# Conformer LayerNorm statistics moved into the first gate quarter, with their buffers relocated over dead storage

A Trainium2 kernel in raw Bass, reviewed for correctness before it was run.

## The reference

~~~python
import jax, jax.numpy as jnp
from jax import lax
import numpy as np
D_MODEL = 1024
BATCH = 1
SEQ = 512
DEPTH = 1
DEC_BATCH = 8
DEC_SEQ = 4
PAST_LEN = 4096
PAGE_SIZE = 128
W_MIX = 512
N_BRANCH = 4
RG_BLOCKS = 8
RG_BLOCK = W_MIX // RG_BLOCKS
RG_CONV = 4
RG_C = 8.0
CONF_CONV = 31
POOL_WINDOWS = (2, 4, 8, 16)
POOL_GROUPS = len(POOL_WINDOWS)
POOL_GW = W_MIX // POOL_GROUPS
POOL_BUF = max(POOL_WINDOWS) - 1
SC_CONV = 3
D_FF = -(-8 * D_MODEL // (3 * 256)) * 256
IN_COLS = 8 * W_MIX + N_BRANCH * D_MODEL
ALPHA = (2 * DEPTH) ** 0.25
BETA = (8 * DEPTH) ** -0.25
LN_EPS = 1e-5
kernel_name = "hybrid_rglru_conformer_pool_shortconv_decode_step"
def layer_norm(x, g, b):
    xf = x.astype(jnp.float32)
    mu = jnp.mean(xf, axis=-1, keepdims=True)
    var = jnp.mean(jnp.square(xf - mu), axis=-1, keepdims=True)
    y = (xf - mu) * lax.rsqrt(var + LN_EPS) * g.astype(jnp.float32) + b.astype(jnp.float32)
    return y.astype(x.dtype)
def causal_dwconv(buf, x, w):
    xp = jnp.concatenate([buf.astype(x.dtype), x], axis=1)
    y = lax.conv_general_dilated(xp, w[:, None, :].astype(x.dtype), window_strides=(1,), padding="VALID",
                                 dimension_numbers=("NWC", "WIO", "NWC"), feature_group_count=x.shape[-1])
    return y, xp[:, -(w.shape[0] - 1):]
def rg_lru(x, h0, w_a, b_a, w_x, b_x, lam):
    bsz, t = x.shape[0], x.shape[1]
    xb = x.reshape(bsz, t, RG_BLOCKS, RG_BLOCK)
    r = jax.nn.sigmoid(jnp.einsum('btnc,ncd->btnd', xb, w_a).reshape(bsz, t, W_MIX) + b_a)
    i = jax.nn.sigmoid(jnp.einsum('btnc,ncd->btnd', xb, w_x).reshape(bsz, t, W_MIX) + b_x)
    log_a = -RG_C * r.astype(jnp.float32) * jax.nn.softplus(-lam.astype(jnp.float32))
    a = jnp.exp(log_a)
    mult = jnp.sqrt(-jnp.expm1(2.0 * log_a))
    b = mult * (i * x).astype(jnp.float32)
    b = b.at[:, 0].add(a[:, 0] * h0.astype(jnp.float32))
    def combine(left, right):
        return (left[0] * right[0], right[0] * left[1] + right[1])
    _, h = lax.associative_scan(combine, (a, b), axis=1)
    return h.astype(x.dtype), h[:, -1].astype(x.dtype)
def pool_mixer(buf, c, start, pool_w, pool_scale):
    bsz, t = c.shape[0], c.shape[1]
    p = jnp.concatenate([buf.astype(c.dtype), c], axis=1).astype(jnp.float32)
    cs = jnp.concatenate([jnp.zeros_like(p[:, :1]), jnp.cumsum(p, axis=1)], axis=1)
    pos = start + jnp.arange(t)
    outs = []
    for g, w in enumerate(POOL_WINDOWS):
        sl = slice(g * POOL_GW, (g + 1) * POOL_GW)
        hi = cs[:, POOL_BUF + 1:POOL_BUF + 1 + t, sl]
        lo = cs[:, POOL_BUF + 1 - w:POOL_BUF + 1 - w + t, sl]
        cnt = jnp.minimum(w, pos + 1).astype(jnp.float32)[None, :, None]
        outs.append((hi - lo) / cnt - p[:, POOL_BUF:, sl])
    m = jnp.concatenate(outs, axis=-1).astype(c.dtype).reshape(bsz, t, POOL_GROUPS, POOL_GW)
    y = jnp.einsum('btgc,gcd->btgd', m, pool_w).reshape(bsz, t, W_MIX) * pool_scale
    return y, p[:, -POOL_BUF:].astype(c.dtype)
def run_layer(x, h0, rg_buf, cf_buf, pool_buf, sc_buf, start,
              w_in, rg_conv_w, rg_conv_b, rg_w_a, rg_b_a, rg_w_x, rg_b_x, rg_lambda,
              cf_conv_w, cf_conv_b, cf_ln_g, cf_ln_b, pool_w, pool_scale, sc_conv_w,
              w_branch, w_out, ln1_g, ln1_b, w_ff_gate, w_ff_up, w_ff_down, ln2_g, ln2_b):
    z = x @ w_in
    a_x, a_gate, b_val, b_gate, c_in, d_b, d_c, d_h, gates = jnp.split(
        z, [W_MIX * k for k in range(1, 9)], axis=-1)
    a_conv, rg_buf_new = causal_dwconv(rg_buf, a_x, rg_conv_w)
    a_h, h_new = rg_lru(a_conv + rg_conv_b, h0, rg_w_a, rg_b_a, rg_w_x, rg_b_x, rg_lambda)
    y_a = a_h * jax.nn.gelu(a_gate)
    glu = b_val * jax.nn.sigmoid(b_gate)
    b_conv, cf_buf_new = causal_dwconv(cf_buf, glu, cf_conv_w)
    y_b = jax.nn.silu(layer_norm(b_conv + cf_conv_b, cf_ln_g, cf_ln_b))
    y_c, pool_buf_new = pool_mixer(pool_buf, c_in, start, pool_w, pool_scale)
    sc_conv, sc_buf_new = causal_dwconv(sc_buf, d_c * d_h, sc_conv_w)
    y_d = d_b * sc_conv
    gate_parts = jnp.split(gates, N_BRANCH, axis=-1)
    branches = (y_a, y_b, y_c, y_d)
    merged = jax.nn.sigmoid(gate_parts[0]) * (branches[0] @ w_branch[0])
    for n in range(1, N_BRANCH):
        merged = merged + jax.nn.sigmoid(gate_parts[n]) * (branches[n] @ w_branch[n])
    x = layer_norm(ALPHA * x + merged @ w_out, ln1_g, ln1_b)
    f = (jax.nn.silu(x @ w_ff_gate) * (x @ w_ff_up)) @ w_ff_down
    x = layer_norm(ALPHA * x + f, ln2_g, ln2_b)
    return x, h_new, rg_buf_new, cf_buf_new, pool_buf_new, sc_buf_new
def setup_inputs(seed: int = 0) -> dict:
    key = jax.random.key(seed)
    ks = iter(jax.random.split(key, 40))
    nrm = lambda shape, s: jax.random.normal(next(ks), shape, jnp.float32) * s
    u = jax.random.uniform(next(ks), (DEPTH, W_MIX), jnp.float32, 0.9, 0.999)
    a_base = u ** (1.0 / RG_C)
    rg_lambda = jnp.log(a_base) - jnp.log1p(-a_base)
    return {
        "x_prompt": nrm((BATCH, SEQ, D_MODEL), 1.0),
        "x_sample": nrm((DEC_BATCH, DEC_SEQ, D_MODEL), 1.0),
        "state_rglru_h": nrm((DEPTH, DEC_BATCH, W_MIX), 0.5),
        "state_rglru_conv": nrm((DEPTH, DEC_BATCH, RG_CONV - 1, W_MIX), 1.0),
        "state_conformer_conv": nrm((DEPTH, DEC_BATCH, CONF_CONV - 1, W_MIX), 0.5),
        "state_pool": nrm((DEPTH, DEC_BATCH, POOL_BUF, W_MIX), 1.0),
        "state_shortconv": nrm((DEPTH, DEC_BATCH, SC_CONV - 1, W_MIX), 1.0),
        "w_in": nrm((DEPTH, D_MODEL, IN_COLS), D_MODEL ** -0.5),
        "rg_conv_w": nrm((DEPTH, RG_CONV, W_MIX), RG_CONV ** -0.5),
        "rg_conv_b": nrm((DEPTH, W_MIX), 0.01),
        "rg_w_a": nrm((DEPTH, RG_BLOCKS, RG_BLOCK, RG_BLOCK), RG_BLOCK ** -0.5),
        "rg_b_a": nrm((DEPTH, W_MIX), 0.01),
        "rg_w_x": nrm((DEPTH, RG_BLOCKS, RG_BLOCK, RG_BLOCK), RG_BLOCK ** -0.5),
        "rg_b_x": nrm((DEPTH, W_MIX), 0.01),
        "rg_lambda": rg_lambda,
        "cf_conv_w": nrm((DEPTH, CONF_CONV, W_MIX), CONF_CONV ** -0.5),
        "cf_conv_b": nrm((DEPTH, W_MIX), 0.01),
        "cf_ln_g": 1.0 + nrm((DEPTH, W_MIX), 0.02),
        "cf_ln_b": nrm((DEPTH, W_MIX), 0.02),
        "pool_w": nrm((DEPTH, POOL_GROUPS, POOL_GW, POOL_GW), POOL_GW ** -0.5),
        "pool_scale": 1.0 + nrm((DEPTH, W_MIX), 0.1),
        "sc_conv_w": nrm((DEPTH, SC_CONV, W_MIX), SC_CONV ** -0.5),
        "w_branch": nrm((DEPTH, N_BRANCH, W_MIX, D_MODEL), BETA * W_MIX ** -0.5),
        "w_out": nrm((DEPTH, D_MODEL, D_MODEL), BETA * D_MODEL ** -0.5),
        "ln1_g": 1.0 + nrm((DEPTH, D_MODEL), 0.02),
        "ln1_b": nrm((DEPTH, D_MODEL), 0.02),
        "w_ff_gate": nrm((DEPTH, D_MODEL, D_FF), D_MODEL ** -0.5),
        "w_ff_up": nrm((DEPTH, D_MODEL, D_FF), D_MODEL ** -0.5),
        "w_ff_down": nrm((DEPTH, D_FF, D_MODEL), BETA * D_FF ** -0.5),
        "ln2_g": 1.0 + nrm((DEPTH, D_MODEL), 0.02),
        "ln2_b": nrm((DEPTH, D_MODEL), 0.02),
    }
def reference(x_prompt, x_sample, state_rglru_h, state_rglru_conv, state_conformer_conv, state_pool,
              state_shortconv, w_in, rg_conv_w, rg_conv_b, rg_w_a, rg_b_a, rg_w_x, rg_b_x, rg_lambda,
              cf_conv_w, cf_conv_b, cf_ln_g, cf_ln_b, pool_w, pool_scale, sc_conv_w, w_branch, w_out,
              ln1_g, ln1_b, w_ff_gate, w_ff_up, w_ff_down, ln2_g, ln2_b):
    weights = (w_in, rg_conv_w, rg_conv_b, rg_w_a, rg_b_a, rg_w_x, rg_b_x, rg_lambda,
               cf_conv_w, cf_conv_b, cf_ln_g, cf_ln_b, pool_w, pool_scale, sc_conv_w,
               w_branch, w_out, ln1_g, ln1_b, w_ff_gate, w_ff_up, w_ff_down, ln2_g, ln2_b)
    bp = x_prompt.shape[0]
    dt = x_prompt.dtype
    yp, ys = x_prompt, x_sample
    p_new = [[] for _ in range(5)]
    s_new = [[] for _ in range(5)]
    for l in range(DEPTH):
        wl = [w[l] for w in weights]
        zero_states = (jnp.zeros((bp, W_MIX), dt),
                       jnp.zeros((bp, RG_CONV - 1, W_MIX), dt),
                       jnp.zeros((bp, CONF_CONV - 1, W_MIX), dt),
                       jnp.zeros((bp, POOL_BUF, W_MIX), dt),
                       jnp.zeros((bp, SC_CONV - 1, W_MIX), dt))
        outp = run_layer(yp, *zero_states, 0, *wl)
        outs = run_layer(ys, state_rglru_h[l], state_rglru_conv[l], state_conformer_conv[l],
                         state_pool[l], state_shortconv[l], PAST_LEN, *wl)
        yp, ys = outp[0], outs[0]
        for k in range(5):
            p_new[k].append(outp[k + 1])
            s_new[k].append(outs[k + 1])
    p_h, p_rgc, p_cf, p_pool, p_sc = [jnp.stack(v, axis=0) for v in p_new]
    s_h, s_rgc, s_cf, s_pool, s_sc = [jnp.stack(v, axis=0) for v in s_new]
    return (yp, ys, p_h, p_rgc, p_cf, p_pool, p_sc, s_h, s_rgc, s_cf, s_pool, s_sc)
_drawn_inputs = setup_inputs
def setup_inputs(seed=0):
    import zlib
    import numpy as np
    out = dict(_drawn_inputs(seed))
    spreads = {}
    factors = {'rg_b_a': 26.544,
     'rg_b_x': 8.0,
     'cf_conv_b': 8.0,
     'cf_ln_g': 31.464,
     'cf_ln_b': 31.41,
     'pool_scale': 4.102,
     'ln1_g': 2.74,
     'ln1_b': 2.691,
     'ln2_g': 8.537,
     'ln2_b': 8.088}
    for name, (base, spread) in spreads.items():
        noise = np.random.default_rng([zlib.crc32(name.encode()), seed]).standard_normal(out[name].shape)
        drawn = base * np.exp(spread * noise) if base else spread * noise
        out[name] = __import__('jax').numpy.asarray(drawn.astype(out[name].dtype))
    for name, factor in factors.items():
        out[name] = (out[name] * factor).astype(out[name].dtype)
    return out
~~~

## The kernel before

This version passed the check below.

Parts that the change does not touch are left out, as marked.

~~~python
from contextlib import ExitStack
import concourse.bass as bass
from concourse import mybir
F32 = mybir.dt.float32
F32R = mybir.dt.float32r
ALU = mybir.AluOpType
ACT = mybir.ActivationFunctionType
ds = bass.ds
P = 128
D = 1024
W = 512
SEQ = 512
B, T = 8, 4
NT = SEQ + B * T
HALF = NT // 2
FF = 2816
KD, KW, KF = D // P, W // P, FF // P
RING = 4
RG_TAPS, CF_TAPS, SC_TAPS, POOL_BUF = 4, 31, 3, 15
ALPHA = 2.0 ** 0.25
EPS = 1e-5
A_X, A_GATE, B_VAL, B_GATE, C_IN, D_B, D_C, D_H = range(8)
IN_ORDER = (B_VAL, B_GATE, D_C, D_H, D_B, C_IN, A_X, A_GATE)
GATE_COL = 8 * W
BRANCH_ORDER = (3, 2, 0, 1)
U_MIX = KW * 8
U_OUT = U_MIX + 4 * 2 * KD
U_FF = U_OUT + KD
QUADS = KF - 2
U_DOWN = U_FF + 4
LANDED_Q = U_FF // RING + 1
DOWN_SPLIT = (8, 8, KF - 16)
U_END = U_DOWN + 3 * KD
T_FF = U_OUT // 2
T_DOWN = T_FF + 2
M_CONV, M_SC, M_H = 0, B * (RG_TAPS - 1), B * (RG_TAPS - 1) + B * (SC_TAPS - 1)
V_RGW = M_H + B
V_RGB, V_BA, V_BX, V_LAM = V_RGW + 4, V_RGW + 5, V_RGW + 6, V_RGW + 7
V_CFW = V_RGW + 8
V_CFB = V_CFW + CF_TAPS
V_CFG, V_CFLB, V_PSC = V_CFB + 1, V_CFB + 2, V_CFB + 3
V_SCW = V_CFB + 4
M_ROWS = V_SCW + SC_TAPS
# ... lines 44 to 64 left out
def build(nc, i_, o_):
    with ExitStack() as ctx:
        def sem(name):
            return ctx.enter_context(nc.semaphore(name))
        CH = NT * 4
        base = (nc.sbuf_base + 63) // 64 * 64
        top = [base]
        def take(nbytes):
            at = top[0]
            top[0] += (nbytes + 31) // 32 * 32
            assert top[0] <= nc.sbuf_usable_end, (name_of[0], top[0], nc.sbuf_usable_end)
            return at
        name_of = [""]
# ... lines 78 to 90 left out
        w_lo = [new(f"w_lo{s}", [P, 8, P], F32R) for s in range(RING)]
        at_f = take(KD * CH)
        at_s = take(4 * CH)
        ident = new("ident", [P, P], F32)
        ones = new("ones", [P, P], F32)
# ... lines 96 to 108 left out
        S = [at(f"scr{j}", [P, NT], F32, at_s + j * CH) for j in range(4)]
        y = [new(f"y{j}", [P, 2 * KW, NT], F32R) for j in range(3)]
        xc = new("xc", [P, KW, NT], F32)
        agate = new("agate", [P, KW, NT], F32)
        bconv = new("bconv", [P, KW, NT], F32)
        sm_hi = new("sm_hi", [P, 12, P], F32R)
        sm_lo = new("sm_lo", [P, 12, P], F32R)
        at_sig = take(2 * CH)
        at_u = take(5 * CH)
        at_st = at_u + 4 * 400
        st_s = at("st_s", [120, 3 * P], F32, at_st)
        st_p = at("st_p", [30, 4 * P], F32, at_st + 4 * 3 * P)
        st_short = at("st_short", [40, P], F32, at_st + 4 * 7 * P)
        sig = [at(f"sig{j}", [P, NT], F32, at_sig + j * CH) for j in range(2)]
        sq_th = at("sq_th", [P, KW, NT], F32, at_u)
        pool_t = at("pool_t", [P, KW, NT], F32, at_u)
        bsq = at("bsq", [P, KW, NT], F32, at_s)
        at_sm = at_r + 6 * KW * CH + 3 * KW * CH
        b_mean, b_std, b_tmp = (at(n, [P, NT], F32, at_sm + j * CH)
                                for j, n in enumerate(("b_mean", "b_std", "b_tmp")))
        packed = at("packed", [P, 400], F32, at_u)
        prod = at("prod", [P, NT], F32, at_sm + 3 * CH + 128)
        Y_D, Y_C, Y_A = y
        at_y = at_r
        th = at("th", [P, KW, NT], F32, at_y + 4 * KW * CH)
        igate = at("igate", [P, KW, NT], F32, at_y + 5 * KW * CH)
        h_rows = at("h_rows", [1 + B, W], F32, at_u + 4 * CH)
        wx_hi = [at(f"wx_hi{s}", [P, 8, P], F32R, at_r + 6 * KW * CH + 4096 * s) for s in range(RING)]
        wx_lo = [at(f"wx_lo{s}", [P, 8, P], F32R, at_r + 6 * KW * CH + 4096 * (RING + s)) for s in range(RING)]
        assert 2 * RING * 4096 <= 3 * KW * CH + 3 * CH + 128
        rsq0, rsq1, acc_r, acc_q, mean_h, tmp_h = (
            at(n, [P, HALF], F32, at_s + j * HALF * 4) for j, n in enumerate(
                ("rsq0", "rsq1", "acc_r", "acc_q", "mean_h", "tmp_h")))
        rsq = (rsq0, rsq1)
        hid = at("hid", [P, KF, NT], F32, at_r + KF * CH)
        h_lo = at("h_lo", [P, KF, NT], F32R, at_r + KF * CH)
        h_hi_a = at("h_hi_a", [P, KD, NT], F32R, at_f)
        h_hi_b = at("h_hi_b", [P, KF - KD, NT], F32R, at_r)
        assert at_r + 2 * KF * CH <= nc.sbuf_usable_end
        def h_hi(k):
            return h_hi_a[:, k, :] if k < KD else h_hi_b[:, k - KD, :]
        NTILE = SEQ // P
        at_k = at_r + (KF - KD) * CH
        r_tok = at("r_tok", [P, NTILE, D], F32, at_k)
        assert at_k + 4 * NTILE * D <= at_r + KF * CH
        at_t = at_r + 2 * KF * CH
        rs_tok = at("rs_tok", [B * T, D], F32, at_t)
        g_row = at("g_row", [P, D], F32, at_t + 4 * D)
        b_row = at("b_row", [P, D], F32, at_v)
        assert 4 * D <= 4 * KW * B * (30 + POOL_BUF) and at_t + 8 * D <= nc.sbuf_usable_end
        KH = KD // 2
        SB = 4 * KH * HALF * 4
# ... lines 161 to 163 left out
        WB = KH * P * 4
        at_w = ([at_r + 2 * SB + j * WB for j in range(6)],
                [at_t + j * WB for j in range(4)] + [at_v + j * WB for j in range(2)])
        assert at_r + 2 * SB + 6 * WB <= at_r + KF * CH
        w_sum = [[at(f"w_sum{p}{j}", [P, KH, P], F32, at_w[p][j]) for j in range(3)] for p in range(2)]
        w_sum_lo = [[at(f"w_sum_lo{p}{j}", [P, KH, P], F32R, at_w[p][j]) for j in range(3)] for p in range(2)]
        w_sum_hi = [[at(f"w_sum_hi{p}{j}", [P, KH, P], F32R, at_w[p][3 + j]) for j in range(3)]
                    for p in range(2)]
        up_1, up_2, gate_1, gate_2, kept_1, kept_2, kept_5 = (
            at(n, [P, HALF], F32, at_s + j * HALF * 4) for j, n in enumerate(
                ("up_1", "up_2", "gate_1", "gate_2", "kept_1", "kept_2", "kept_5")))
        def nth(q, d, per=1):
# ... lines 176 to 190 left out
        sm_raw = at("sm_raw", [P, 12, P], F32, at_i + 4 * D + 16 * W + 4 * P)
        assert at_i + 4 * D + 16 * W + 4 * P + 48 * P <= at_y + 6 * KW * CH
        PAD_A, PAD_B, PAD_C, PAD_D = RG_TAPS - 1, CF_TAPS - 1, POOL_BUF, SC_TAPS - 1
        t2 = [at_f]
        def pad(name, n, dt=F32):
            off = t2[0]
            t2[0] += (4 * n + 31) // 32 * 32
            assert t2[0] <= at_s + 4 * CH, name
            return at(name, [P, n], dt, off)
        def padded(w):
# ... lines 201 to 207 left out
        win = [pad("win0", padded(PAD_C)),
               at("win1", [P, padded(PAD_C)], F32, at_st + 4 * 9 * P)]
        assert at_st + 4 * 9 * P + 4 * padded(PAD_C) <= at_u + 5 * CH
        main = ctx.enter_context(nc.psum_tensor("main", [P, 4, 512], F32))
        aux = ctx.enter_context(nc.psum_tensor("aux", [P, 4, 512], F32))
# ... lines 213 to 221 left out
        LAST = ((2, NTILE + 1, 2 * P, NT), (0, 2, 0, 2 * P))
# ... lines 223 to 243 left out
        raw_landed = [sem(f"raw_landed{s}") for s in range(RING)]
        w_hi_ready, w_lo_ready = sem("w_hi_ready"), sem("w_lo_ready")
        unit_done = sem("unit_done")
        tile_out = [sem("tile_out0"), sem("tile_out1")]
        glu_made, db_used, cin_used, ax_used = map(
            sem, ("glu_made", "db_used", "cin_used", "ax_used"))
        tails_taken, tails_out, tails_stored = sem("tails_taken"), sem("tails_out"), sem("tails_stored")
        rows_packed = sem("rows_packed")
        dve = sem("dve_steps")
        yd_ready = sem("yd_ready")
        conf_done = sem("conf_done")
        side_done, side_out = sem("side_done"), sem("side_out")
        yc_ready, sqrt_ready = sem("yc_ready"), sem("sqrt_ready")
        yc_split, yc_made = sem("yc_split"), sem("yc_made")
        pool_own = sem("pool_steps")
        bsq_summed, th_ready = sem("bsq_summed"), sem("th_ready")
        ya_ready, yb_ready = sem("ya_ready"), sem("yb_ready")
        h_turned, h_copied = sem("h_turned"), sem("h_copied")
        bsq_ready, bvar_ready, bstd_ready, bnorm_ready, bsig_ready = map(
            sem, ("bsq_ready", "bvar_ready", "bstd_ready", "bnorm_ready", "bsig_ready"))
        merged_ready = sem("merged_ready")
        r_ready, rsq_ready, stat_done = sem("r_ready"), sem("rsq_ready"), sem("stat_done")
        half_done, half_out = sem("half_done"), sem("half_out")
        sq_summed, acc_ready, gelu_ready = sem("sq_summed"), sem("acc_ready"), sem("gelu_ready")
        var_ready, std_ready = sem("var_ready"), sem("std_ready")
        norm_ready, affine_ready, x1_hi_ready, x1_lo_ready = map(
            sem, ("norm_ready", "affine_ready", "x1_hi_ready", "x1_lo_ready"))
        hid_hi_ready, hid_lo_ready = map(sem, ("hid_hi_ready", "hid_lo_ready"))
        x_sum_ready, x_sum_hi_ready, x_sum_lo_ready = map(
            sem, ("x_sum_ready", "x_sum_hi_ready", "x_sum_lo_ready"))
        t1_ready, t2_ready, t3_ready, t4_ready = map(sem, ("t1_ready", "t2_ready", "t3_ready", "t4_ready"))
# ... lines 275 to 305 left out
        def _(sp):
            nc.disable_value_cache = True
            def unit(u, s, src):
                if not (isinstance(u, int) and u < RING):
                    sp.wait_ge(w_lo_ready, u - (RING - 1))
                sp.dma_start(raw[s][:, 0:src.shape[1], :], src).then_inc(raw_landed[s], 16)
# ... lines 312 to 412 left out
        def _(pool):
# ... lines 414 to 429 left out
            pool.memset(d_b[:, 0:1], 0.0).then_inc(db_used, 1)
            def lo(u, s, n):
                pool.wait_ge(w_hi_ready, u + 1)
                pool.tensor_tensor(w_lo[s][:, 0:n, :], raw[s][:, 0:n, :], w_hi[s][:, 0:n, :].bitcast(F32),
                                   ALU.subtract).then_inc(w_lo_ready, 1)
            for u in range(RING):
                lo(u, u, 8)
            own = Chain(pool, pool_own)
            link, after = own.link, own.after
# ... lines 439 to 469 left out
            for c in range(KW):
                for j in range(8):
                    u = RING + 8 * c + j
                    lo(u, u % RING, 8 if u < U_MIX else (8, KW)[u % 2])
                    if c == 0 and j == 2:
                        pool.wait_ge(sm_hi_ready, 1)
                        pool.tensor_tensor(sm_lo[:, :, :], sm_raw[:, :, :], sm_hi[:, :, :].bitcast(F32),
                                           ALU.subtract).then_inc(sm_lo_ready, 1)
                    if j == 5:
                        window_step(c, 0)
                        if c >= 1:
                            window_step(c, 1)
                    if j == 6:
                        for step in range(2, c + 1):
                            window_step(c, step)
                    if j == 7:
                        window_mean(c)
            with pool.Fori(1, 16 // RING) as i:
                for u in range(RING):
                    lo(i * RING + (U_MIX + u), u, (8, KW)[u % 2])
            pool.wait_ge(bsq_ready, 1)
            after(link(pool.tensor_tensor(bsq[:, 0, :], bsq[:, 0, :], bsq[:, 1, :], ALU.add)))
            link(pool.tensor_tensor(bsq[:, 0, :], bsq[:, 0, :], bsq[:, 2, :], ALU.add))
            after(link(pool.tensor_tensor(bsq[:, 1, :], bconv[:, 0, :], bconv[:, 1, :], ALU.add)))
            link(pool.tensor_tensor(bsq[:, 0, :], bsq[:, 0, :], bsq[:, 3, :], ALU.add))
            after(link(pool.tensor_tensor(bsq[:, 1, :], bsq[:, 1, :], bconv[:, 2, :], ALU.add)))
            pool.tensor_tensor(bsq[:, 1, :], bsq[:, 1, :], bconv[:, 3, :], ALU.add).then_inc(bsq_summed, 1)
            with pool.Fori(16 // RING, (U_OUT - U_MIX) // RING) as i:
                for u in range(RING):
                    lo(i * RING + (U_MIX + u), u, (8, KW)[u % 2])
            def lo_to(u, dst, src_hi, s):
                pool.wait_ge(w_hi_ready, u + 1)
                pool.tensor_tensor(dst[:, :, :], raw[s][:, :, :], src_hi[:, :, :].bitcast(F32),
                                   ALU.subtract).then_inc(w_lo_ready, 1)
            def x1_lo(h, k):
                cols = slice(h * HALF, (h + 1) * HALF)
                pool.wait_ge(x1_hi_ready, h * KD + k + 1)
                pool.tensor_tensor(x_lo[:, k, cols], merged[:, k, cols], x_hi[:, k, cols].bitcast(F32),
                                   ALU.subtract).then_inc(x1_lo_ready, 1)
            for u in range(RING):
                lo(U_OUT + u, u, 8)
            for m in range(RING):
                lo_to(U_OUT + RING + m, wx_lo[m], wx_hi[m], m)
            lo(U_FF, 0, 8)
            lo(U_FF + 1, 1, 8)
            for k in range(KD):
                x1_lo(0, k)
                if k % 4 == 3:
                    lo(U_FF + 2 + k // 4, 2 + k // 4, 8)
            for k in range(KD):
                x1_lo(1, k)
            with pool.Fori(0, KD // 4) as i:
                for j in range(12):
                    lo(i * 12 + (U_DOWN + j), j % RING, DOWN_SPLIT[j % 3])
            pool.wait_ge(row_vecs, 32)
            for n, (j, cols) in enumerate(((3, slice(0, D)), (2, slice(D // 2, D)), (1, slice(D // 2, D)))):
                t = r_tok[:, j, cols]
                pool.wait_ge(row_normed, n + 1)
# ... lines 528 to 531 left out
        def _(act):
            def hi(u, s):
                count = (u // RING) * 16 + 16 if isinstance(u, int) else u_quot(u, s)
                if isinstance(u, int) and u >= U_DOWN:
                    count += QUADS // 2 * 16
                act.wait_ge(raw_landed[s], count)
                act.activation(w_hi[s][:, :, :], raw[s][:, :, :], ACT.Copy).then_inc(w_hi_ready, 1)
            def u_quot(u, s):
                return (u - s) * (16 // RING) + 16
            def in_tile(idx, c, ahead=True):
                kind = IN_ORDER[idx]
                u = c * 8 + idx
# ... lines 544 to 546 left out
                if kind == B_VAL:
                    act.wait_ge(glu_made, c + 1)
                    act.activation(halves(b_val[:, :]), ps, ACT.Copy).then_inc(out_sem, 1)
                elif kind == B_GATE:
                    act.activation(halves(b_sig[:, :]), ps, ACT.Sigmoid).then_inc(out_sem, 1)
                elif kind == D_C:
                    act.activation(halves(d_c[:, :]), ps, ACT.Copy).then_inc(out_sem, 1)
                elif kind == D_B:
                    act.wait_ge(db_used, c + 1)
                    act.activation(halves(d_b[:, :]), ps, ACT.Copy).then_inc(out_sem, 1)
                elif kind in (C_IN, A_X):
                    buf, w, used = ((cin_pad, PAD_C, cin_used) if kind == C_IN
                                    else (ax_pad, PAD_A, ax_used))
# ... lines 560 to 602 left out
            def store_tails(c):
# ... lines 604 to 610 left out
                for dst, r0, r1, src in (
# ... lines 612 to 617 left out
                    act.dma_start(rows3(o_[dst])[r0:r1, cols], src).then_inc(tails_stored, 16)
            with act.Fori(0, KW - 1) as c:
                for idx in range(2, 8):
                    in_tile(idx, c)
# ... lines 622 to 631 left out
            def used(u, s):
                act.wait_ge(unit_done, u + 1)
                hi(u + RING, s)
            def side(j):
                if j < KW:
                    act.wait_ge(side_done, j + 1)
                    act.activation(halves(pool_t[:, j, :]), aslot(j % 2), ACT.Copy,
                                   scale=miscT[:, j, V_PSC:V_PSC + 1]).then_inc(side_out, 1)
                    act.wait_ge(side_out, j + 1)
                    act.activation(Y_C[:, j, :], pool_t[:, j, :], ACT.Copy).then_inc(yc_ready, 1)
                elif j % 2:
                    c = (j - KW) // 2
                    act.wait_ge(side_done, j + 1)
                    for s, dst, b in ((0, th, V_BA), (1, igate, V_BX)):
                        act.activation(halves(dst[:, c, :]), aslot(s), ACT.Sigmoid,
                                       bias=miscT[:, c, b:b + 1]).then_inc(side_out, 1)
            def pairs(q, i, tails=False, jobs=False, deviation=False):
                u = i * 4 + (U_MIX + 16 * q)
                gate(u, 0, 0)
                if tails:
                    pack_tails(KW - 1)
                if jobs:
                    side(4 * (i - 1))
                used(u + 1, 1)
                if jobs:
                    side(4 * (i - 1) + 1)
                if tails:
                    store_tails(KW - 1)
                if deviation:
                    act.wait_ge(bvar_ready, 1)
                    act.activation(b_std[:, :], b_std[:, :], ACT.Sqrt).then_inc(bstd_ready, 1)
                if q == 2:
                    act.wait_ge(bnorm_ready, i + 1)
                    act.activation(S[3][:, :], S[2][:, :], ACT.Sigmoid).then_inc(bsig_ready, 1)
                gate(u + 2, 2, 1)
                if jobs:
                    side(4 * (i - 1) + 2)
                used(u + 3, 3)
                if jobs:
                    side(4 * (i - 1) + 3)
            act.wait_ge(lam_ready, 1)
            act.activation(spv[:, 1, :], spv[:, 0, :], ACT.Exp).then_inc(z_ready, 1)
            pairs(0, 0, tails=True)
            act.wait_ge(tile_out[1], U_MIX // 2 + 2)
            act.activation(bsq[:, :, :], bconv[:, :, :], ACT.Square).then_inc(bsq_ready, 1)
            act.wait_ge(tails_stored, 1 + 9 * 16 * KW)
            act.activation(agate[:, :, :], agate[:, :, :], ACT.Gelu_apprx_tanh).then_inc(gelu_ready, 1)
            for i in range(1, KD // 2):
                pairs(0, i, jobs=True)
            act.wait_ge(side_out, 3 * KW)
            act.wait_ge(spv_ready, 1)
            for c in range(KW):
                act.activation(th[:, c, :], th[:, c, :], ACT.Tanh, scale=spv[:, 7, c:c + 1])\
                   .then_inc(th_ready, 1)
            act.wait_ge(th_ready, KW)
            act.wait_ge(yc_split, KW)
            act.activation(sq_th[:, :, :], th[:, :, :], ACT.Sqrt, bias=1e-30).then_inc(sqrt_ready, 1)
            pairs(1, 0, deviation=True)
            for q in range(1, 4):
                with act.Fori(1 if q == 1 else 0, KD // 2) as i:
                    pairs(q, i)
                if q == 2:
                    act.wait_ge(h_turned, 1)
                    act.activation(h_rows[:, :], aux[0:1 + B, 0, :], ACT.Copy).then_inc(h_copied, 1)
            def square(h, m):
                act.wait_ge(r_ready, h * KD + m + 1)
                part = merged[:, m, h * HALF:(h + 1) * HALF]
                if m == 0:
                    if h == 1:
                        act.wait_ge(acc_ready, 1)
                        act.wait_ge(sq_summed, KD - 2)
                    act.activation(sum_r, part, ACT.Copy)
                    act.activation(sum_q, part, ACT.Square).then_inc(rsq_ready, 1)
                    return
                if m == 1 and h == 1:
                    act.wait_ge(stat_done, 1)
                elif h * (KD - 2) + m - 2 > 0:
                    act.wait_ge(sq_summed, h * (KD - 2) + m - 2)
                act.activation(rsq[m % 2][:, :], part, ACT.Square).then_inc(rsq_ready, 1)
# ... lines 711 to 726 left out
            for m in range(KD):
                if m < RING:
                    act.wait_ge(raw_landed[m], ((U_OUT + RING) // RING) * 16 + 16)
                    act.activation(wx_hi[m][:, :, :], raw[m][:, :, :], ACT.Copy).then_inc(w_hi_ready, 1)
                square(0, m)
            for m in range(KD):
                if m < RING:
                    act.wait_ge(unit_done, U_OUT + m + 1)
                    hi(U_FF + m, m)
                square(1, m)
                if m == 0:
                    std(0)
                elif m <= 4:
                    affine(0, (2 * m - 2, 2 * m - 1))
            def x_sum_high(j):
# ... lines 742 to 887 left out
        def _(pe):
            def passes(ps, pairs, last):
                n = len(pairs)
                for k, (wh, wl, xh, xl) in enumerate(pairs):
# ... lines 892 to 895 left out
                return mm
            def unit(u, s, xs, ps_slot, first=True, last=True, n0=0, ready=None):
                pe.wait_ge(w_lo_ready, u + 1)
                n = len(xs)
# ... lines 900 to 953 left out
            def turn_tails(c):
                pe.wait_ge(ax_used, c + 2)
                pe.wait_ge(tails_out, c + 1)
                for j, (buf, w) in enumerate(((ax_pad, PAD_A), (glu_pad, PAD_B), (cin_pad, PAD_C),
                                              (dch_pad, PAD_D))):
                    pe.transpose(aux[0:30, 1, j * P:j * P + P], buf[:, w + SEQ - 30:w + SEQ], ident[:, :])
# ... lines 960 to 962 left out
                pe.transpose(aux[0:40, 0, 3 * P:4 * P], packed[:, 360:400], ident[:, :])\
                  .then_inc(tails_taken, 1)
            with pe.Fori(0, KW - 1) as c:
                for idx in range(2, 8):
                    in_tile(idx, c)
# ... lines 968 to 970 left out
            for idx in range(2, 8):
                in_tile(idx, KW - 1)
            def side(j):
                if j == 0:
                    pe.wait_ge(sm_lo_ready, 1)
                    pe.wait_ge(conf_done, KW)
                if j < KW:
                    c, t, src = j, 2 * KW + j, Y_C
                    pe.wait_ge(yc_made, c + 1)
                else:
                    c = (j - KW) // 2
                    t, src = ((j - KW) % 2) * KW + c, Y_A
                    pe.wait_ge(ax_used, c + 2)
                if j >= 2:
                    pe.wait_ge(side_out, j - 1)
                passes(aslot(j % 2), [(sm_hi[:, t, :], sm_lo[:, t, :], src[:, c, :], src[:, KW + c, :])],
                       True).then_inc(side_done, 1)
            def b_sums():
                pe.wait_ge(bsq_summed, 1)
                for s, src in ((0, bsq[:, 1, :]), (1, bsq[:, 0, :])):
                    pe.wait_ge(side_out, 3 * KW - 1 + s)
                    for h in range(2):
                        mm = pe.matmul(aslot(s)[:, h, :], ones[:, :], src[:, h * HALF:(h + 1) * HALF],
                                       start=True, stop=True)
                    mm.then_inc(side_done, 1)
            def pairs(q, i, xs, branch_ready, tails=False, jobs=False, deviation=False):
                for mm_ in range(2):
                    u = i * 4 + (U_MIX + 16 * q + 2 * mm_)
                    t2_ = i * 2 + ((U_MIX + 16 * q) // 2 + mm_ + 1)
                    pe.wait_ge(tile_out[0], t2_)
                    unit(u, 2 * mm_, x_in, 0)
                    if deviation and mm_ == 0:
                        b_sums()
                    if jobs:
                        side(4 * (i - 1) + 2 * mm_)
                    pe.wait_ge(tile_out[1], t2_)
                    pe.wait_ge(branch_ready, KW)
                    unit(u + 1, 2 * mm_ + 1, xs, 1)
                    if tails and mm_ == 0:
                        turn_tails(KW - 1)
                    if jobs:
                        side(4 * (i - 1) + 2 * mm_ + 1)
            for q in range(4):
                yq = (Y_D, Y_C, Y_A, Y_D)[q]
                xs = [(yq[:, k, :], yq[:, KW + k, :]) for k in range(KW)]
                if q == 3:
                    for c in range(KW):
                        mm = pe.transpose(aux[0:1 + B, 0, c * P:c * P + P], h_last[:, c, :], ident[:, :])
                    mm.then_inc(h_turned, 1)
                branch_ready = (yd_ready, yc_split, ya_ready, yb_ready)[q]
                if q == 0:
                    for i in range(KD // 2):
                        pairs(0, i, xs, branch_ready, tails=(i == 0), jobs=(i > 0))
                    continue
                if q == 1:
                    pairs(1, 0, xs, branch_ready, deviation=True)
                with pe.Fori(1 if q == 1 else 0, KD // 2) as i:
                    pairs(q, i, xs, branch_ready)
            def half_unit(hi_w, lo_w, xs, bank, h, ready=None, n0=0, first=True, last=True, k0=0):
                cols = slice(h * HALF, (h + 1) * HALF)
                for k, (xh, xl) in enumerate(xs, k0):
                    if ready:
                        pe.wait_ge(ready, n0 + k + 1)
                    for j, (w, x) in enumerate(((lo_w, xh), (hi_w, xl), (hi_w, xh))):
                        mm = pe.matmul(bank, w[:, k, :], x[:, cols], start=(first and k == k0 and j == 0),
                                       stop=(last and k == k0 + len(xs) - 1 and j == 2))
                return mm
            def sums(h):
                pe.wait_ge(acc_ready, h + 1)
                pe.wait_ge(sq_summed, (h + 1) * (KD - 2))
                b0, b1 = norm_row[h]
                pe.matmul(b0, ones[:, :], acc_r[:, :], start=True, stop=False)
                pe.matmul(b1, ones[:, :], acc_q[:, :], start=True, stop=False)
                pe.wait_ge(r_ready, (h + 1) * KD)
                pe.matmul(b0, ones[:, :], merged[:, KD - 1, h * HALF:(h + 1) * HALF], start=False, stop=True)
                pe.wait_ge(rsq_ready, (h + 1) * KD)
                pe.matmul(b1, ones[:, :], rsq[(KD - 1) % 2][:, :], start=False, stop=True)\
                  .then_inc(stat_done, 1)
            xs = [(Y_C[:, k, :], Y_A[:, k, :]) for k in range(KD)]
            for slot_ in range(2):
                pe.wait_ge(tile_out[slot_], U_OUT // 2 + 1)
            for h in range(2):
                for m in range(KD):
# ... lines 1054 to 1056 left out
                    if h == 0:
                        pe.wait_ge(w_lo_ready, U_OUT + m + 1)
                    w = (w_hi[m], w_lo[m]) if m < RING else (wx_hi[m - RING], wx_lo[m - RING])
                    if step < RING:
                        half_unit(*w, xs[:KD - 1], main[:, step, 0:HALF], 0,
                                  ready=merged_ready if step == 0 else None, last=False)
                        if step == RING - 1:
                            pe.wait_ge(merged_ready, KD)
                            for j in range(RING):
                                half_unit(w_hi[j], w_lo[j], xs[KD - 1:], main[:, j, 0:HALF], 0,
                                          first=False, k0=KD - 1).then_inc(half_done, 1)
                        continue
                    half_unit(*w, xs, main[:, step % 4, 0:HALF], h)\
                        .then_inc((half_done, unit_done)[h], 1)
                    if step == KD:
# ... lines 1072 to 1074 left out
            for j in range(4):
# ... lines 1076 to 1080 left out
                if j == 0:
                    half_unit(w_hi[j], w_lo[j], x_in[:KH], ff_bank(j, 0), 0, ready=x1_lo_ready, last=False)
                    sums(1)
                    half_unit(w_hi[j], w_lo[j], x_in[KH:], ff_bank(j, 0), 0, ready=x1_lo_ready,
                              first=False, k0=KH)
                else:
                    half_unit(w_hi[j], w_lo[j], x_in, ff_bank(j, 0), 0)
# ... lines 1088 to 1101 left out
            def sum_x(j):
                return [(x_sum_hi[:, j, k, :], x_sum_lo[:, j, k, :]) for k in range(KH)]
            def multiply(bank, hi_w, lo_w, k0, xs, first=False):
                for k, (xh, xl) in enumerate(xs):
                    for j, (w, x) in enumerate(((lo_w, xh), (hi_w, xl), (hi_w, xh))):
# ... lines 1107 to 1113 left out
            def quad(q, p, before):
# ... lines 1115 to 1120 left out
                else:
                    pe.wait_ge(tile_out[0], T_FF + 2)
                multiply(bank_a, *left, 0, block_x(0, 1), first=True).then_inc(p1_done, 1)
                pe.wait_ge(t_lo_ready, nth(q, 1, 3))
                if has(q, 2):
                    pe.wait_ge(c12_ready, nth(q, -1))
                else:
                    pe.wait_ge(tile_out[1], T_FF + 2)
                    pe.wait_ge(x_sum_lo_ready, 1)
                multiply(bank_c, *sums_[0], 0, sum_x(0), first=True).then_inc(p5_done, 1)
                if has(q, 1):
                    last_product(before, 1 - p)
# ... lines 1133 to 1139 left out
                else:
                    pe.wait_ge(tile_out[q], T_FF + 3)
                multiply(bank_b, *left, KH, block_x(KH, 1), first=True).then_inc(p2_done, 1)
                pe.wait_ge(right_lo_ready, nth(q, 1))
                pe.wait_ge(kept_5_ready, nth(q, 1))
# ... lines 1145 to 1212 left out
        def _(ve):
# ... lines 1214 to 1355 left out
            def product(q, i, mm):
                u = i * 4 + (U_MIX + 16 * q + 2 * mm)
                ve.wait_ge(tile_out[0], i * 2 + ((U_MIX + 16 * q) // 2 + mm + 2))
                ve.wait_ge(unit_done, u + 2)
                m = i * 2 + mm
# ... lines 1361 to 1364 left out
                ve.tensor_tensor(halves(prod[:, :]), slot(1), halves(sig[mm][:, :]), ALU.mult)\
                  .then_inc(tile_out[1], 1)
                ve.wait_ge(tile_out[1], i * 2 + ((U_MIX + 16 * q) // 2 + mm + 2))
                v = link(ve.tensor_tensor(merged[:, m, :], merged[:, m, :], prod[:, :], ALU.add))
                after(v)
# ... lines 1370 to 1400 left out
                after(link(ve.scalar_tensor_tensor(halves(var[:, :]), aslot(1), 1.0 / n, halves(prod2[:, :]),
                                                   ALU.mult, ALU.subtract)))
                ve.tensor_scalar(var[:, :], var[:, :], 0.0, EPS, ALU.max, ALU.add).then_inc(sem_out, 1)
            ve.wait_ge(tails_taken, KW + 1)
            ve.wait_ge(yc_made, KW)
            for i in range(KD // 2):
                for mm in range(2):
                    product(0, i, mm)
                if i == 0:
                    softplus()
                if i == 1:
                    for c in range(KW):
                        ve.wait_ge(yc_ready, c + 1)
                        ve.tensor_tensor(Y_C[:, c + KW, :], pool_t[:, c, :], Y_C[:, c, :].bitcast(F32),
                                         ALU.subtract).then_inc(yc_split, 1)
            for q in range(1, 4):
                if q == 1:
                    ve.wait_ge(side_done, 3 * KW + 2)
                    statistics(W, b_mean, b_std, b_tmp, bvar_ready)
                if q == 2:
                    ve.wait_ge(bstd_ready, 1)
                    after(link(ve.reciprocal(b_std[:, :], b_std[:, :])))
                ch.flush()
                with ve.Fori(0, KD // 2) as i:
                    ch.enter(i, (0, 2 + PER_REC, 2 + PER_B, 4)[q])
                    if q == 2:
                        t = bconv[:, i, :]
                        after(link(ve.tensor_tensor(t, t, b_mean[:, :], ALU.subtract)))
                        after(link(ve.tensor_tensor(t, t, b_std[:, :], ALU.mult)))
                        ve.tensor_scalar(S[2][:, :], t, vec(i, V_CFG), vec(i, V_CFLB), ALU.mult, ALU.add)\
                          .then_inc(bnorm_ready, 1)
                    if q == 1:
                        ve.wait_ge(sqrt_ready, 1)
                        ve.wait_ge(gelu_ready, 1)
                        decay_and_input(i)
                    product(q, i, 0)
                    if q == 1:
                        recurrence(i)
# ... lines 1439 to 1452 left out
            def residual_half(h, m):
                step, cols = h * KD + m, slice(h * HALF, (h + 1) * HALF)
                bank = main[:, step % 4, 0:HALF]
                ve.wait_ge((half_done, unit_done)[h], (0, U_OUT)[h] + m + 1)
                ve.scalar_tensor_tensor(bank, x_lo[:, m, cols].bitcast(F32), ALPHA, bank,
                                        ALU.mult, ALU.add).then_inc(half_out, 1)
# ... lines 1459 to 1715 left out
N_SMALL = 21
PER_REC = 14
PER_B = 4
_INS = ["x_prompt", "x_sample", "state_rglru_h", "state_rglru_conv", "state_conformer_conv", "state_pool",
# ... lines 1720 to 1722 left out
_OUTS = [("y_prompt", (1, SEQ, D)), ("y_sample", (B, T, D)),
# ... lines 1724 to 1727 left out
def kernel(**inputs):
# ... lines 1729 to 1733 left out
    for name in _INS:
        a = _np.ascontiguousarray(inputs[name])
        arrays[f"in_{name}"] = a
        ins[name] = nc.dram_tensor(f"in_{name}", a.shape, mybir.dt.from_np(a.dtype), kind="ExternalInput").ap()
    for name, shape in _OUTS:
        outs[name] = nc.dram_tensor(f"out_{name}", shape, F32, kind="ExternalOutput").ap()
# ... lines 1740 to 1743 left out
~~~

## The change

The change takes the conformer branch's mean and variance off the boundary between the first and second gate quarters. The ones-matmuls run in the third iteration of quarter 0, after the pool-weight jobs have drained the aux banks. Square root and reciprocal then overlap the remaining RG-LRU gate jobs. `b_std` moves onto the spent pool weights, `b_mean` to the tail of the `at_u` area and `b_tmp` onto a consumed square buffer. A new semaphore, `b_summed`, separates these sums from `side_done`.

~~~diff
--- before.py
+++ after.py
@@ -123,10 +123,12 @@
         sq_th = at("sq_th", [P, KW, NT], F32, at_u)
         pool_t = at("pool_t", [P, KW, NT], F32, at_u)
         bsq = at("bsq", [P, KW, NT], F32, at_s)
         at_sm = at_r + 6 * KW * CH + 3 * KW * CH
-        b_mean, b_std, b_tmp = (at(n, [P, NT], F32, at_sm + j * CH)
-                                for j, n in enumerate(("b_mean", "b_std", "b_tmp")))
+        b_std = at("b_std", [P, NT], F32, at_sm + 4096)
+        b_mean = at("b_mean", [P, NT], F32, at_u + 4 * CH)
+        b_tmp = at("b_tmp", [P, NT], F32, at_s + 2 * CH)
+        assert 4096 + CH <= 3 * CH + 128
         packed = at("packed", [P, 400], F32, at_u)
         prod = at("prod", [P, NT], F32, at_sm + 3 * CH + 128)
         Y_D, Y_C, Y_A = y
         at_y = at_r
@@ -255,9 +257,9 @@
         side_done, side_out = sem("side_done"), sem("side_out")
         yc_ready, sqrt_ready = sem("yc_ready"), sem("sqrt_ready")
         yc_split, yc_made = sem("yc_split"), sem("yc_made")
         pool_own = sem("pool_steps")
-        bsq_summed, th_ready = sem("bsq_summed"), sem("th_ready")
+        bsq_summed, th_ready, b_summed = sem("bsq_summed"), sem("th_ready"), sem("b_summed")
         ya_ready, yb_ready = sem("ya_ready"), sem("yb_ready")
         h_turned, h_copied = sem("h_turned"), sem("h_copied")
         bsq_ready, bvar_ready, bstd_ready, bnorm_ready, bsig_ready = map(
             sem, ("bsq_ready", "bvar_ready", "bstd_ready", "bnorm_ready", "bsig_ready"))
@@ -483,19 +485,18 @@
                         for step in range(2, c + 1):
                             window_step(c, step)
                     if j == 7:
                         window_mean(c)
-            with pool.Fori(1, 16 // RING) as i:
-                for u in range(RING):
-                    lo(i * RING + (U_MIX + u), u, (8, KW)[u % 2])
+            for u in range(RING):
+                lo(U_MIX + RING + u, u, (8, KW)[u % 2])
             pool.wait_ge(bsq_ready, 1)
             after(link(pool.tensor_tensor(bsq[:, 0, :], bsq[:, 0, :], bsq[:, 1, :], ALU.add)))
             link(pool.tensor_tensor(bsq[:, 0, :], bsq[:, 0, :], bsq[:, 2, :], ALU.add))
             after(link(pool.tensor_tensor(bsq[:, 1, :], bconv[:, 0, :], bconv[:, 1, :], ALU.add)))
             link(pool.tensor_tensor(bsq[:, 0, :], bsq[:, 0, :], bsq[:, 3, :], ALU.add))
             after(link(pool.tensor_tensor(bsq[:, 1, :], bsq[:, 1, :], bconv[:, 2, :], ALU.add)))
             pool.tensor_tensor(bsq[:, 1, :], bsq[:, 1, :], bconv[:, 3, :], ALU.add).then_inc(bsq_summed, 1)
-            with pool.Fori(16 // RING, (U_OUT - U_MIX) // RING) as i:
+            with pool.Fori(2, (U_OUT - U_MIX) // RING) as i:
                 for u in range(RING):
                     lo(i * RING + (U_MIX + u), u, (8, KW)[u % 2])
             def lo_to(u, dst, src_hi, s):
                 pool.wait_ge(w_hi_ready, u + 1)
@@ -644,9 +645,9 @@
                     act.wait_ge(side_done, j + 1)
                     for s, dst, b in ((0, th, V_BA), (1, igate, V_BX)):
                         act.activation(halves(dst[:, c, :]), aslot(s), ACT.Sigmoid,
                                        bias=miscT[:, c, b:b + 1]).then_inc(side_out, 1)
-            def pairs(q, i, tails=False, jobs=False, deviation=False):
+            def pairs(q, i, tails=False, jobs=False):
                 u = i * 4 + (U_MIX + 16 * q)
                 gate(u, 0, 0)
                 if tails:
                     pack_tails(KW - 1)
@@ -656,9 +657,9 @@
                 if jobs:
                     side(4 * (i - 1) + 1)
                 if tails:
                     store_tails(KW - 1)
-                if deviation:
+                if q == 0 and i == 2:
                     act.wait_ge(bvar_ready, 1)
                     act.activation(b_std[:, :], b_std[:, :], ACT.Sqrt).then_inc(bstd_ready, 1)
                 if q == 2:
                     act.wait_ge(bnorm_ready, i + 1)
@@ -685,9 +686,9 @@
                    .then_inc(th_ready, 1)
             act.wait_ge(th_ready, KW)
             act.wait_ge(yc_split, KW)
             act.activation(sq_th[:, :, :], th[:, :, :], ACT.Sqrt, bias=1e-30).then_inc(sqrt_ready, 1)
-            pairs(1, 0, deviation=True)
+            pairs(1, 0)
             for q in range(1, 4):
                 with act.Fori(1 if q == 1 else 0, KD // 2) as i:
                     pairs(q, i)
                 if q == 2:
@@ -982,33 +983,38 @@
                     t, src = ((j - KW) % 2) * KW + c, Y_A
                     pe.wait_ge(ax_used, c + 2)
                 if j >= 2:
                     pe.wait_ge(side_out, j - 1)
+                if j == KW:
+                    pe.wait_ge(bvar_ready, 1)
                 passes(aslot(j % 2), [(sm_hi[:, t, :], sm_lo[:, t, :], src[:, c, :], src[:, KW + c, :])],
                        True).then_inc(side_done, 1)
             def b_sums():
                 pe.wait_ge(bsq_summed, 1)
                 for s, src in ((0, bsq[:, 1, :]), (1, bsq[:, 0, :])):
-                    pe.wait_ge(side_out, 3 * KW - 1 + s)
+                    pe.wait_ge(side_out, KW - 1 + s)
                     for h in range(2):
                         mm = pe.matmul(aslot(s)[:, h, :], ones[:, :], src[:, h * HALF:(h + 1) * HALF],
                                        start=True, stop=True)
-                    mm.then_inc(side_done, 1)
-            def pairs(q, i, xs, branch_ready, tails=False, jobs=False, deviation=False):
+                mm.then_inc(b_summed, 1)
+            def pairs(q, i, xs, branch_ready, tails=False, jobs=False):
                 for mm_ in range(2):
                     u = i * 4 + (U_MIX + 16 * q + 2 * mm_)
                     t2_ = i * 2 + ((U_MIX + 16 * q) // 2 + mm_ + 1)
                     pe.wait_ge(tile_out[0], t2_)
                     unit(u, 2 * mm_, x_in, 0)
-                    if deviation and mm_ == 0:
+                    early = q == 0 and i == 2 and mm_ == 0
+                    if early:
                         b_sums()
-                    if jobs:
+                    elif jobs:
                         side(4 * (i - 1) + 2 * mm_)
                     pe.wait_ge(tile_out[1], t2_)
                     pe.wait_ge(branch_ready, KW)
                     unit(u + 1, 2 * mm_ + 1, xs, 1)
                     if tails and mm_ == 0:
                         turn_tails(KW - 1)
+                    if early:
+                        side(4 * (i - 1) + 2 * mm_)
                     if jobs:
                         side(4 * (i - 1) + 2 * mm_ + 1)
             for q in range(4):
                 yq = (Y_D, Y_C, Y_A, Y_D)[q]
@@ -1022,9 +1028,9 @@
                     for i in range(KD // 2):
                         pairs(0, i, xs, branch_ready, tails=(i == 0), jobs=(i > 0))
                     continue
                 if q == 1:
-                    pairs(1, 0, xs, branch_ready, deviation=True)
+                    pairs(1, 0, xs, branch_ready)
                 with pe.Fori(1 if q == 1 else 0, KD // 2) as i:
                     pairs(q, i, xs, branch_ready)
             def half_unit(hi_w, lo_w, xs, bank, h, ready=None, n0=0, first=True, last=True, k0=0):
                 cols = slice(h * HALF, (h + 1) * HALF)
@@ -1412,15 +1418,14 @@
                     for c in range(KW):
                         ve.wait_ge(yc_ready, c + 1)
                         ve.tensor_tensor(Y_C[:, c + KW, :], pool_t[:, c, :], Y_C[:, c, :].bitcast(F32),
                                          ALU.subtract).then_inc(yc_split, 1)
-            for q in range(1, 4):
-                if q == 1:
-                    ve.wait_ge(side_done, 3 * KW + 2)
+                    ve.wait_ge(b_summed, 1)
                     statistics(W, b_mean, b_std, b_tmp, bvar_ready)
-                if q == 2:
+                if i == 2:
                     ve.wait_ge(bstd_ready, 1)
                     after(link(ve.reciprocal(b_std[:, :], b_std[:, :])))
+            for q in range(1, 4):
                 ch.flush()
                 with ve.Fori(0, KD // 2) as i:
                     ch.enter(i, (0, 2 + PER_REC, 2 + PER_B, 4)[q])
                     if q == 2:
~~~

## The check

The check is the build for the chip, then a run in the instruction-level simulator with its race detector on. The run must end, and the outputs must be finite and agree with the reference within bounds. The ways it can end:

A. it passes
B. a data race: two accesses to the same memory (SBUF, PSUM or DRAM) that nothing orders, a PSUM bank conflict among them
C. a semaphore race: a wait that different increments can meet, or an increment or clear that is not ordered with a wait and can change what the wait sees
D. deadlock or hang: instructions wait on each other for ever, whether the build finds the cycle, the simulator stops, or the run times out
E. NaN or inf turns up in an output or on the way
F. wrong values: finite, but they differ from the reference by more than the check allows
G. a read of memory that was never written or still holds another tile's data, or an access out of bounds
H. the build refuses the kernel: no space, an operand or instruction that the hardware rules do not allow, or a check of the builder such as low-precision accumulation
I. the chip stops the program with an error

## The review, before the run

**Unit and semaphore counts.** The pool's straight run covers `U_MIX+4..U_MIX+7`, and `Fori(2, 16)` covers `U_MIX+8..U_MIX+63`, so no unit is lost or repeated. `bsq_summed` is issued before `lo(U_MIX+8)`, so PE's unit at i=2 cannot starve the sums. `side_done` now ends at 12. ACT's visible waits reach at most 12, and the old wait for 14 is gone.

**Aux banks.** `b_sums` waits `side_out` at 3 and 4, which are the drains of sides 2 and 3, the last users of `aslot(0)` and `aslot(1)`. Side 4 waits `bvar_ready`, so it cannot overwrite sums that the vector engine still reads. Side 5 follows on the same engine. Safe.

**Deadlock.** At i=2, PE runs `unit(u)`, `b_sums`, `unit(u+1)`, side 4, side 5. The vector engine has issued `product(0,1,1)` (`tile_out[1]` = 21) before it waits `b_summed`, so PE's wait for 21 is met. ACT takes side 5 (`side_done` ≥ 6) before its square root, and by then PE needs only `bvar_ready`. No cycle.

**`b_tmp`** is `bsq[:, 2, :]`. The pool's read of that plane completes inside its chain before `bsq_summed`. Safe.

**`b_mean`** sits at `at_u + 8704`. `pool_t` and `sq_th` end exactly there. `win1` spans 6208 to about 8924, but `ve.wait_ge(yc_made, KW)` and `b_summed` come after its last use. `h_rows` shares the address, but ACT writes it only after `bnorm_ready` reaches 4. Safe.

**`prod`** lies inside `sm_lo`. The removed `side_done` wait used to protect it. Now `sqrt_ready` does, because ACT took `side_done` ≥ 12 before issuing it. Safe.

**`b_std` deserves the least trust.** With `at_y = at_r`, the three `y` tensors take 6·KW·CH and `xc`, `agate`, `bconv` take 3·KW·CH, all multiples of 32 bytes. `at_sm` is therefore the start of `sm_hi`. This assumes the hidden definition of `at_r` is the start of `y`, which the `th` and `wx_hi` aliases agree with.

`sm_hi` is 12·128·4 = 6144 bytes, so `sm_lo` starts at `at_sm + 6144`. Offset 4096 is tile 8, the first pool-weight tile. Tiles 8 to 11 are dead after sides 0 to 3, but they hold only 2048 bytes. `b_std` needs CH = 544·4 = 2176, so it covers 4096 to 6272. Its last 128 bytes are `sm_lo[:, 0, 0:32]`. The new assert, `4096 + CH <= 3 * CH + 128`, checks only the limit below `prod`.

Tile 0 is still live. Side 4 has c=0 and t=0, and it passes `sm_lo[:, 0, :]` to PE. It waits `bvar_ready`, so `statistics` has always written the variance plus EPS over those 32 columns by then. The low-part weights for output channels 0 to 31 of `rg_w_a` become the variances of the 32 sample tokens.

Every partition holds the same value, because `ones` broadcasts the sums. Each affected preactivation gains the variance times the sum of 128 inputs. With a variance near 0.3 and a channel sum near 11, that is about ±3 before the sigmoid, for prompt and sample tokens alike. The recurrence gate, `h`, `y_a` and everything downstream are wrong by far more than rounding.

**Is it a race instead?** The variance write reaches side 4 through `bvar_ready`. The earlier pool write to `sm_lo` reaches the vector engine through `sm_lo_ready`, PE and `b_summed`. ACT's in-place square root follows side 5's `side_done` wait, and the reciprocal follows `bstd_ready`. All these accesses are ordered, so the race detector has no conflict to report. The values stay finite, because the sigmoid bounds the gate and the variance is clamped.

**Build.** All addresses stay inside allocated areas. In `early` and in ACT's new test, `q == 0` short-circuits before a loop register is compared.

Chances: A 9, B 8, C 1, D 2, E 2, F 71, G 4, H 2, I 1.

Forecast: F

## The result

The version read memory that it had not written, or went out of bounds.

~~~text
RuntimeError: Attempt to read data for sbuf tensor sm_lo_87 (id: 44) accessed memory that's potentially conflicting with
  - b_std_96 (line 80, 
~~~

## The repair

A later version passed the same check. Against the failing version:

~~~diff
--- before.py
+++ after.py
@@ -118,22 +118,22 @@
         at_st = at_u + 4 * 400
         st_s = at("st_s", [120, 3 * P], F32, at_st)
         st_p = at("st_p", [30, 4 * P], F32, at_st + 4 * 3 * P)
         st_short = at("st_short", [40, P], F32, at_st + 4 * 7 * P)
         sig = [at(f"sig{j}", [P, NT], F32, at_sig + j * CH) for j in range(2)]
         sq_th = at("sq_th", [P, KW, NT], F32, at_u)
         pool_t = at("pool_t", [P, KW, NT], F32, at_u)
         bsq = at("bsq", [P, KW, NT], F32, at_s)
         at_sm = at_r + 6 * KW * CH + 3 * KW * CH
-        b_std = at("b_std", [P, NT], F32, at_sm + 4096)
+        b_std = at("b_std", [P, NT], F32, at_v)
         b_mean = at("b_mean", [P, NT], F32, at_u + 4 * CH)
         b_tmp = at("b_tmp", [P, NT], F32, at_s + 2 * CH)
-        assert 4096 + CH <= 3 * CH + 128
+        assert CH <= 4 * KW * B * 30
         packed = at("packed", [P, 400], F32, at_u)
         prod = at("prod", [P, NT], F32, at_sm + 3 * CH + 128)
         Y_D, Y_C, Y_A = y
         at_y = at_r
         th = at("th", [P, KW, NT], F32, at_y + 4 * KW * CH)
         igate = at("igate", [P, KW, NT], F32, at_y + 5 * KW * CH)
         h_rows = at("h_rows", [1 + B, W], F32, at_u + 4 * CH)
         wx_hi = [at(f"wx_hi{s}", [P, 8, P], F32R, at_r + 6 * KW * CH + 4096 * s) for s in range(RING)]
         wx_lo = [at(f"wx_lo{s}", [P, 8, P], F32R, at_r + 6 * KW * CH + 4096 * (RING + s)) for s in range(RING)]
~~~

## Why

**The fault.** The line `b_std = at("b_std", [P, NT], F32, at_sm + 4096)` places a 2176-byte row in a 2048-byte gap.

`NT` is 512 + 8·4 = 544, so `CH = NT * 4` is 2176 bytes. `sm_hi` is `[P, 12, P]` in four-byte elements, or 6144 bytes per partition, and `sm_lo` follows it. The three `y` tensors fill `6 * KW * CH`, and `xc`, `agate` and `bconv` fill `3 * KW * CH`. With `at_r` as the start of `y`, `at_sm` is therefore the start of `sm_hi`. The definition of `at_r` is left out, but the tool's message agrees with this layout.

Offset 4096 is tile 8 of `sm_hi`. Tiles 8 to 11 are the pool weights (`2 * KW + j` in `side`), and they are finished after sides 0 to 3. They end at offset 6144. `b_std` runs from 4096 to 6272, so its last 128 bytes are `sm_lo[:, 0, 0:32]`. Those bytes hold columns 512 to 543 of `b_std`, the 32 sample tokens.

**Order of events.**
- In quarter 0, the `i = 1` trip issues sides 0 to 3.
- In the `i = 2` trip PE runs `b_sums()`. The vector engine passes `ve.wait_ge(b_summed, 1)` and runs `statistics(W, b_mean, b_std, b_tmp, bvar_ready)`, which fills `b_std`.
- PE then issues `side(4 * (i - 1) + 2 * mm_)`, which is side 4. For it c = 0 and t = 0, so its operands include `sm_lo[:, 0, :]`.
- The new `if j == KW: pe.wait_ge(bvar_ready, 1)` guarantees that the statistics are written before side 4 reads.

By then 128 bytes of `sm_lo` tile 0 were last written as `b_std`. A read through `sm_lo` is refused: "Attempt to read data for sbuf tensor sm_lo_87 (id: 44) accessed memory that's potentially conflicting with", followed by `b_std_96`. The run stops there, before any output is compared.

The old placement, `at_sm + j * CH`, also lay over the small weights. It was safe because `ve.wait_ge(side_done, 3 * KW + 2)` held the statistics until every small-weight job was done. The change moved the statistics ahead of sides 4 to 11. The new assert, `4096 + CH <= 3 * CH + 128`, compares `b_std` only with the start of `prod` and says nothing about `sm_lo`.

**The repair.** `b_std = at("b_std", [P, NT], F32, at_v)` removes the fault, because `b_std` no longer shares a byte with `sm_lo` or `sm_hi`. This is a cure and does not merely silence the check: side 4 now reads the weights that the pool engine wrote.

No other offset over these four tiles of `sm_hi` would have served. Tile 7 just below them is still needed by side 11, and `sm_lo` tile 0 just above them is needed by side 4.

The new `assert CH <= 4 * KW * B * 30` compares 2176 with 4·4·8·30 = 3840. It guards the size of the new place and changes nothing at run time.

The repaired version keeps the new places of `b_mean` and `b_tmp`, `b_summed`, the reordered jobs, the unrolled pool loop and `Fori(2, ...)`, and it passes. None of them is the fault.

**Not settled.** The message is cut off, so it does not show the refused instruction or the bytes. Side 4 is inferred from the code as the first read of `sm_lo` after the write. Whether the tool judged by bytes or by whole tensors is not shown. The definition of `at_v`, what it held before, and its last use are in lines left out. That it lies clear of `sm_hi` and `sm_lo`, and that this use is safe, rest on the repaired version passing.

## On a chip

Yes, by the code: PE would take the variances of the 32 sample tokens as the low-part weights for the first 32 columns of tile 0, giving finite but wrong gate preactivations. The `bvar_ready` wait orders the write before the read, so this would happen every time. It rests on the address arithmetic and the semaphores in the code; not run on a chip.

## The review in hindsight

The review found the cause exactly: "it covers 4096 to 6272. Its last 128 bytes are `sm_lo[:, 0, 0:32]`". It also named side 4 as the reader and saw that the new assert looks only at `prod`. It then chose F and gave G 4.

What went wrong is the step from "so the race detector has no conflict to report. The values stay finite" to F. The result contradicts neither claim, but the review took the overlap, once a race was excluded, to show mainly in the output comparison.

The code shows another stopping point. The bytes were last written through the name `b_std` and are read through the name `sm_lo`, two allocations laid over each other with `at`, and nothing rewrites `sm_lo` in between. A simulator that tracks which tensor's data a byte holds stops at that read, and this comes before any output is compared. The damage described as wrong gates is what would follow if the read were allowed.

The checks of `b_mean`, `b_tmp`, the unit counts and the semaphores are consistent with the repair, which keeps all of those lines and passes.

## What to carry to other kernels

When a buffer moves onto storage said to be spent, compute its first and last byte against every neighbour, and name the last reader of each tile it touches. An assert should bound the nearest live neighbour; here it bounded `prod` and missed `sm_lo`. When work moves earlier, check again every overlay that an older wait protected. A correctly ordered overwrite of live data is no race, yet the simulator can stop at the read before any output is compared.
